# Two-layer mixed-attention backbone with a routed 32-expert feed-forward

A Trainium2 kernel in Tile, and a series of changes to it. Each change is traced through the code, then its result is given.

Each of two layers runs retention, attention and Fourier branches, then routes every token to two of 32 experts; layer 0 covers six 128-token tiles, layer 1 the last four. `norm2` stores normalised tokens in `h2_d[l]` as two 512-wide rows per token and records each token's row code, second-expert offset and weight in `V`. In the expert loop `prep` turns one-hot matmuls into gather and scatter indices and gathers rows into one of three `xgs` buffers, two experts ahead of `block`. `block` handles 64 tokens with TensorE, ScalarE and VectorE work and scatters the result into `y_d[l]`; a second `block` per expert sits under `tc.If(n > 64)`. Slots of the tagged pools and tracked dependencies order this work, except that the scatters are declared independent of one another, and the final loop reads both experts' results for each token through `yv`.

## The inputs

The reference program's inputs, by name, type and shape:

~~~text
x: float32 [1, 512, 1024]
c: float32 [1, 1024]
ctx: float32 [1, 256, 1024]
c_ctx: float32 [1024]
norm_mix: float32 [2, 1024]
norm_ffn: float32 [2, 1024]
w_ada: float32 [2, 1024, 6144]
b_ada: float32 [2, 6144]
w_in: float32 [2, 1024, 6400]
attn_sink: float32 [2, 8]
ret_decay_fwd: float32 [2, 8]
ret_decay_bwd: float32 [2, 8]
w_branch_attn: float32 [2, 512, 1024]
w_branch_fourier: float32 [2, 512, 1024]
w_branch_ret: float32 [2, 512, 1024]
w_out: float32 [2, 1024, 1024]
w_router_group: float32 [2, 1024, 4]
b_router_group: float32 [2, 4]
w_router_expert: float32 [2, 1024, 32]
b_router_expert: float32 [2, 32]
w_exp_gate: float32 [2, 32, 1024, 512]
w_exp_up: float32 [2, 32, 1024, 512]
w_exp_down: float32 [2, 32, 512, 1024]
norm_final: float32 [1024]
~~~

## The kernel

This version passes the check below. Parts that the changes do not touch are left out, as marked.

~~~python
import math
from contextlib import ExitStack
import numpy as np
import concourse.bass as bass
import concourse.tile as tile
from concourse import mybir
from concourse._compat import with_exitstack
F32 = mybir.dt.float32
R32 = mybir.dt.float32r
I32 = mybir.dt.int32
U32 = mybir.dt.uint32
AF = mybir.ActivationFunctionType
OP = mybir.AluOpType
AX = mybir.AxisListType
ET = mybir.EngineType
PSUM = bass.MemoryType.PSUM
DRAM = bass.MemoryType.DRAM
D = 1024
NT = 6
T = 768
NE = 32
NEG = -1.0e30
BIG = 4194304.0
# ... lines 24 to 27 left out
def bcast_rows(ap_row, n):
    return bass.AP(tensor=ap_row.tensor, offset=ap_row.offset, ap=[[0, 128], [1, n]])
def bmid(ap, n):
    return ap.unsqueeze(1).broadcast_to([ap.shape[0], n, ap.shape[1]])
def blast(ap, n):
    k = len(ap.shape)
    return ap.unsqueeze(k).broadcast_to(list(ap.shape) + [n])
@with_exitstack
def tile_backbone(ctx: ExitStack, tc: tile.TileContext, a: dict, out: bass.AP, stop=None, dbg=None):
    nc = tc.nc
    PE, ACT, DVE, POOL, SP = nc.tensor, nc.scalar, nc.vector, nc.gpsimd, nc.sync
    big = ctx.enter_context(tc.tile_pool(name="big", bufs=10))
    raws = ctx.enter_context(tc.tile_pool(name="raws", bufs=4))
    hls = ctx.enter_context(tc.tile_pool(name="hls", bufs=3))
    w2 = ctx.enter_context(tc.tile_pool(name="w2", bufs=8))
    cst = ctx.enter_context(tc.tile_pool(name="cst", bufs=1))
    sm = ctx.enter_context(tc.tile_pool(name="sm", bufs=2))
    psmm = ctx.enter_context(tc.tile_pool(name="psmm", bufs=3, space=PSUM))
    pssc = ctx.enter_context(tc.tile_pool(name="pssc", bufs=2, space=PSUM))
    pstr = ctx.enter_context(tc.tile_pool(name="pstr", bufs=2, space=PSUM))
    psov = ctx.enter_context(tc.tile_pool(name="psov", bufs=1, space=PSUM))
    drp = ctx.enter_context(tc.tile_pool(name="drp", bufs=1, space=DRAM))
    cnt = [0]
    def nm(s):
        cnt[0] += 1
        return f"{s}_{cnt[0]}"
    def chunk(name, dtype=F32):
        return big.tile([128, 4096], dtype, name=nm(name), tag="c16")
    def W2(name, n=512, dtype=F32):
        return w2.tile([128, n], dtype, name=nm(name), tag="w2")
    def ps(pool, tag):
        return pool.tile([128, 512], F32, name=nm(tag), tag=tag)
    def psm():
        return ps(psmm, "mm")
    def pss():
        return ps(pssc, "sc")
    def pst():
        return ps(pstr, "tr")
    def pso():
        return ps(psov, "ov")
    def small(n, name, dtype=F32, bufs=2):
        return sm.tile([128, n], dtype, name=nm(name), tag=name, bufs=bufs)
    def const(n, name, src=None, dtype=F32):
        t = cst.tile([128, n], dtype, name=name)
        if src is not None:
            SP.dma_start(t, src)
        return t
    mod_d = drp.tile([2, 2, 6144], F32, name="mod_d")
    h2_d = [drp.tile([2 * n, 512], F32, name=f"h2_d{n}") for n in (768, 512)]
    y_d = [drp.tile([4 * n, 512], F32, name=f"y_d{n}") for n in (768, 512)]
    x_d = drp.tile([512, 1024], F32, name="x_d")
    ident = const(128, "ident", a["ident"])
    iota1 = const(128, "iota1", bcast_rows(a["iota"][0:1, 0:128], 128))
    iota0 = const(32, "iota0", bcast_rows(a["iota"][1:2, 0:32], 32))
    tri = const(128, "tri", a["tri"])
    ones = const(128, "ones")
    DVE.memset(ones, 1.0)
    mhalf = const(16, "mhalf")
    DVE.memset(mhalf, -0.5)
    tok2 = const(NT, "tok2", a["tok2"])
    hbm2 = const(1, "hbm2", a["hbm2"])
    cs = cst.tile([128, 8 * 32], F32, name="cs", tag="V_")
# ... lines 90 to 93 left out
    def rsqrt(dst, src, n):
        POOL.tensor_tensor(dst, src, mhalf[:, 0:n], op=OP.pow)
    def ada_bank(l, q):
        acc = pso()
        for k2 in range(4):
            w = chunk("wada")
            SP.dma_start(w, a["w_ada"][l, q, k2])
            for kk in range(2):
                kc = k2 * 2 + kk
                for c in range(4):
                    o = (kk * 4 + c) * 512
                    PE.matmul(acc[c * 32:c * 32 + 32, :], cs3[:, kc, :], w[:, o:o + 512],
                              start=kc == 0, stop=kc == 7, skip_group_check=True)
        b = W2("bada")
        SP.dma_start(b, a["b_ada"][l, q])
        row = W2("arow")
        DVE.tensor_tensor(row, acc, b, op=OP.add)
        if q != 1:
            m = W2("amul")
            SP.dma_start(m, a["mrow"][l, q // 2])
            ad = W2("aadd")
            SP.dma_start(ad, a["cadd"][q // 2])
            DVE.tensor_tensor(row, row, ad, op=OP.add)
# ... lines 117 to 132 left out
    def ada_rows(l, q):
        row = ada_bank(l, q)
        for c in range(4):
            o = (q * 4 + c) * 512
            SP.dma_start(mod_d[l, :, o:o + 512], row[c * 32:c * 32 + 2, :])
    def mod_bcast(dst, l, st, which):
        SP.dma_start(dst, bcast_rows(mod_d[l, st:st + 1, which * 1024:which * 1024 + 1024], 1024))
    def split_load(src):
        r = raws.tile([128, 512], F32, name=nm("raw"), tag="raw")
        SP.dma_start(r, src)
        hl = hls.tile([128, 2, 512], R32, name=nm("hl"), tag="hl")
        ACT.copy(hl[:, 0], r)
        DVE.tensor_tensor(hl[:, 1], r, hl[:, 0].bitcast(F32), op=OP.subtract)
        return hl
    def split_to(dh, dl, src):
        ACT.copy(dh, src)
        DVE.tensor_tensor(dl, src, dh.bitcast(F32), op=OP.subtract)
    def make_h(l, xt_l, xt_c):
        a1, b1 = ab[l]
        hH, hL, hC = chunk("hH", R32), chunk("hL", R32), chunk("hC", R32)
        hH3 = hH.rearrange("p (k n) -> p k n", k=8)
        hL3 = hL.rearrange("p (k n) -> p k n", k=8)
        hC4 = hC.rearrange("p (w k n) -> p w k n", w=2, k=8)
        for seg, (xt, n, st) in enumerate(((xt_l, 4, 0), (xt_c, 2, 1))):
            for kc in range(8):
                t = pst()
                for i in range(n):
                    PE.transpose(t[:, i * 128:i * 128 + 128], xt[:, i, kc * 128:kc * 128 + 128], ident)
                f = W2("hf", n * 128)
                j = st * 8 + kc
                ACT.activation(f, t[:, 0:n * 128], AF.Identity, bias=b1[:, j:j + 1], scale=a1[:, j:j + 1])
                if seg == 0:
                    dh, dl = hH3[:, kc, :], hL3[:, kc, :]
                else:
                    dh, dl = hC4[:, 0, kc, :], hC4[:, 1, kc, :]
                DVE.tensor_copy(dh, f)
                DVE.tensor_tensor(dl, f, dh.bitcast(F32), op=OP.subtract)
        lat = (hH3, hL3, 512)
        cx = (hC4[:, 0], hC4[:, 1], 256)
        return lat, cx
    def proj(l, ft, segs):
        w = [split_load(a["w_in"][l, ft, hh]).rearrange("p w (k c) -> p w k c", k=4) for hh in range(2)]
        res = [psm() for _ in segs]
        for hh in range(2):
            for o, (h, lo, n) in zip(res, segs):
                for k in range(4):
                    kc = hh * 4 + k
                    wh, wl = w[hh][:, 0, k, :], w[hh][:, 1, k, :]
                    PE.matmul(o[:, 0:n], wh, h[:, kc, :], start=kc == 0, stop=False)
                    PE.matmul(o[:, 0:n], wh, lo[:, kc, :], start=False, stop=False)
                    PE.matmul(o[:, 0:n], wl, h[:, kc, :], start=False, stop=kc == 7)
        return [o[:, 0:n] for o, (_, _, n) in zip(res, segs)]
    SWAP = [(i + 16) % 32 for i in range(32)]
    def rot(dst, p, cos, sin):
        s = W2("shuf")
        DVE.tensor_tensor(dst, p, cos, op=OP.mult)
        DVE.stream_shuffle(s, p, SWAP)
        POOL.tensor_tensor(s, s, sin, op=OP.mult)
        POOL.tensor_tensor(dst, dst, s, op=OP.add)
    def to_tokens(dst, src, segs):
        for lo, n in segs:
            t = pst()
            for i in range(n):
                PE.transpose(t[:, i * 128:i * 128 + 128], src(lo + i), ident)
            ACT.copy(dst[:, lo:lo + n, :], t[:, 0:n * 128].rearrange("p (i c) -> p i c", i=n))
    def log_sigmoid(dst, x, n, tag):
        e, z, z2, p = (small(n, f"ls{i}{tag}") for i in range(4))
        DVE.tensor_scalar(e, x, -1.0, None, op0=OP.mult)
        DVE.tensor_tensor(e, e, x, op=OP.max)
# ... lines 202 to 204 left out
        DVE.tensor_tensor(z, z, e, op=OP.mult)
        DVE.tensor_tensor(z2, z, z, op=OP.mult)
        DVE.tensor_scalar(p, z2, 1.0 / 17, 1.0 / 15, op0=OP.mult, op1=OP.add)
        for k in (13, 11, 9, 7, 5, 3, 1):
            DVE.tensor_tensor(p, p, z2, op=OP.mult)
            DVE.tensor_scalar(p, p, 1.0 / k, None, op0=OP.add)
        DVE.tensor_tensor(p, p, z, op=OP.mult)
        DVE.tensor_scalar(z, x, 0.0, None, op0=OP.min)
        DVE.scalar_tensor_tensor(dst, p, -2.0, z, op0=OP.mult, op1=OP.add)
    def layer(l, xt_l, xt_c):
        full = l == 0
        TL = [0, 1, 2, 3, 4, 5] if full else [2, 3, 4, 5]
        TN = len(TL) * 128
        lat, cx = make_h(l, xt_l, xt_c)
        both = [cx, lat]
        qsegs = both if full else [lat]
        csl, lsl = slice(0, 256), slice(256, 768)
        t1 = chunk("t1")
        SP.dma_start(t1[:, 0:T1_KA], a["t1"])
        CA, SA = t1[:, T1_CA:T1_CA + 512], t1[:, T1_SA:T1_SA + 512]
        CR, SR = t1[:, T1_CR:T1_CR + 512], t1[:, T1_SR:T1_SR + 512]
        mask = t1[:, T1_MASK:T1_MASK + 384]
        ka = t1[:, T1_KA:T1_KA + 768]
        va = t1[:, T1_VA:T1_VA + 768].rearrange("p (t c) -> p t c", t=6)
        misc = chunk("misc")
        dec = small(16, "dec")
        SP.dma_start(dec, bcast_rows(a["dec"][l:l + 1], 16))
        lg = cst.tile([128, 16], F32, name=f"lg{l}", tag="lg")
        log_sigmoid(lg, dec, 16, "a")
        decp = small(8, "decp")
        for hf in range(2):
            src = a["decp"][l, hf:hf + 1]
            SP.dma_start(decp[hf * 64:hf * 64 + 64, :],
                         bass.AP(tensor=src.tensor, offset=src.offset, ap=[[0, 64], [1, 8]]))
        lgp = cst.tile([128, 8], F32, name=f"lgp{l}", tag="lgp")
        log_sigmoid(lgp, decp, 8, "b")
        t3 = W2("t3")
        SP.dma_start(t3, a["t3"])
        E1, E2 = t3[:, T3_E1:T3_E1 + 128], t3[:, T3_E2:T3_E2 + 128]
        Dt = misc[:, 0:1024].rearrange("p (h i) -> p h i", h=8)
        XI = misc[:, 1024:2048].rearrange("p (g d i) -> p g d i", g=4, d=2)
# ... lines 246 to 254 left out
        g128 = cst.tile([128, 8], F32, name=f"g128{l}", tag="g128")
        ACT.activation(g128, lgp, AF.Exp, scale=128.0)
        Z = cst.tile([128, 16], F32, name=f"Z{l}", tag="Z")
        zc = small(2, "zc")
        SP.dma_start(zc, a["zc"])
        DVE.tensor_scalar(Z[:, 0:8], lg[:, 0:8], zc[:, 0:1], None, op0=OP.mult)
# ... lines 261 to 263 left out
        sink = cst.tile([128, 8], F32, name=f"sink{l}", tag="sink")
# ... lines 265 to 267 left out
        def o_tiles(b):
            oT[b] = chunk("o" + b, R32).rearrange("p (w g n) -> p w g n", w=2, g=4)
            if full:
                if b == "A":
                    octx[b] = octx["R2"][:, 1]
                else:
                    octx[b + "2"] = chunk("oc" + b, R32).rearrange("p (b w g n) -> p b w g n", b=2, w=2, g=4)
                    octx[b] = octx[b + "2"][:, 0]
        def ret_proj(p):
# ... lines 277 to 288 left out
            pc, pl = proj(l, p * 4 + 2, both)
            vc, vl = W2("vc", 256), W2("vl")
            ACT.copy(vc, pc)
            ACT.copy(vl, pl)
            to_tokens(vtok, lambda i: (vc[:, i * 128:i * 128 + 128] if i < 2 else vl[:, (i - 2) * 128:(i - 1) * 128]),
                      ((0, 2), (2, 4)))
            for (o, seg) in zip(proj(l, p * 4 + 3, qsegs), ([csl, lsl] if full else [lsl])):
                s = W2("sig", seg.stop - seg.start)
                ACT.activation(s, o, AF.Sigmoid)
                DVE.tensor_tensor(sgr[:, seg], o, s, op=OP.mult)
            return k, q, vtok, sgr, ktok
        def ret_chain(p, st):
# ... lines 301 to 303 left out
            SD = rb[:, 1536:3072].rearrange("p (h t i) -> p h t i", h=2, t=6)
# ... lines 305 to 309 left out
            for d in range(2):
                POOL.tensor_tensor(qx[:, d, qs].rearrange("p (t i) -> p t i", t=nt),
                                   q[:, qs].rearrange("p (t i) -> p t i", t=nt),
                                   bmid(XI[:, p, d, :], nt), op=OP.mult)
# ... lines 314 to 347 left out
            oo = [pss(), pss()]
            for t in TL:
                ts = slice(t * 128, t * 128 + 128)
                dirs = [d for d in range(2) if (t, d) not in ((0, 0), (1, 1))]
                for h in range(2):
                    PE.matmul(oo[h][:, t * 64:t * 64 + 64], SD[:, h, t, :], vtok[:, t, h * 64:h * 64 + 64],
                              start=True, stop=False, skip_group_check=True)
                for d in dirs:
                    for h in range(2):
                        hs = slice(h * 64, h * 64 + 64)
                        PE.matmul(oo[h][:, t * 64:t * 64 + 64], qx[hs, d, ts], St[hs, t, d, :],
                                  start=False, stop=d == dirs[-1], skip_group_check=True)
            n = len(TL)
            t0 = TL[0]
            cen = rb[:, 1536:1536 + 768].rearrange("p (t h e) -> p t h e", t=6, h=2)[:, t0:6]
            sq = rb[:, 2304:2304 + 768].rearrange("p (t h e) -> p t h e", t=6, h=2)[:, t0:6]
            mu = small(2 * n, "mu")
            mu3 = mu.rearrange("p (t h) -> p t h", h=2)
            for h in range(2):
                ov = oo[h][:, t0 * 64:384].rearrange("p (t e) -> p t e", t=n)
                DVE.tensor_reduce(mu3[:, :, h], ov, axis=AX.X, op=OP.add, negate=True)
            DVE.tensor_scalar(mu, mu, 1.0 / 64, None, op0=OP.mult)
# ... lines 370 to 389 left out
        def att_q(g, aq):
            r = proj(l, 18 + g, qsegs)
            rot(aq[:, g * 768 + 256:g * 768 + 768], r[-1], CA, SA)
            if full:
                ACT.copy(aq[:, g * 768:g * 768 + 256], r[0])
        def att(g, aq, aa, abt):
            q = aq[:, g * 768:g * 768 + 768]
            def one(qt, par, osb, oi):
                S = aa[:, par * 1280:par * 1280 + 1280].rearrange("p (h n) -> p h n", h=2)
                PT = abt[:, par * 1280:par * 1280 + 1280].rearrange("p (h i q) -> p h i q", h=2, i=5)
# ... lines 400 to 439 left out
                W = nl * 128 + 256
# ... lines 441 to 478 left out
        def fou_proj(g, fa):
            fu = fa[:, 0:768]
            for o, seg in zip(proj(l, 22 + g, qsegs), ([csl, lsl] if full else [lsl])):
                ACT.copy(fu[:, seg], o)
        def fou(g, fa, t2):
            fu = fa[:, 0:768]
            AB = fa[:, 768:768 + 1536].rearrange("p (t c) -> p t c", t=6)
            CF = t2[:, T2_CF:T2_CF + 256]
            LT = t2[:, T2_LAT:T2_LAT + 2064].rearrange("p (t w n) -> p t w n", t=4, w=2)
            CT = t2[:, T2_CTX:T2_CTX + 1024].rearrange("p (t w n) -> p t w n", t=2, w=2)
            for t0 in range(TL[0], 6, 2):
                o = pss()
                for i in range(2):
                    t = t0 + i
                    PE.matmul(o[:, i * 256:i * 256 + 256], fu[:, t * 128:t * 128 + 128], CF, start=True, stop=True)
                ACT.copy(AB[:, t0:t0 + 2, :], o.rearrange("p (t c) -> p t c", t=2))
            if full:
                o = pss()
# ... lines 497 to 502 left out
            for w, dst in ((0, e), (1, o)):
                for t in range(4):
                    PE.matmul(dst[:, 0:258], AB[:, 2 + t, w * 128:w * 128 + 128], LT[:, t, w, :], start=t == 0, stop=t == 3)
            es = W2("es", 258)
            ACT.copy(es, e[:, 0:258])
            f = W2("ff")
            DVE.tensor_tensor(f[:, 0:257], es[:, 0:257], o[:, 0:257], op=OP.subtract)
            DVE.tensor_tensor(f[:, 257:512], es[:, 255:0:-1], o[:, 255:0:-1], op=OP.add)
# ... lines 511 to 513 left out
        for p in range(4):
# ... lines 515 to 518 left out
            if p == 3:
# ... lines 520 to 522 left out
                pc, pl = proj(l, 17, both)
                vc, vl = W2("vac", 256), W2("val")
                ACT.copy(vc, pc)
                ACT.copy(vl, pl)
# ... lines 527 to 564 left out
        for bi, b in enumerate("RAF"):
# ... lines 566 to 570 left out
            for d in range(8):
# ... lines 572 to 574 left out
                for gps, (o, n, yacc) in zip(gp, srcs):
                    sg = W2("sg", n)
                    ACT.activation(sg, gps, AF.Sigmoid)
                    p = psm()
                    for k in range(4):
                        PE.matmul(p[:, 0:n], w[:, 0, k, :], o[:, 0, k, :], start=k == 0, stop=False)
                        PE.matmul(p[:, 0:n], w[:, 0, k, :], o[:, 1, k, :], start=False, stop=False)
                        PE.matmul(p[:, 0:n], w[:, 1, k, :], o[:, 0, k, :], start=False, stop=k == 3)
                    y = yacc[:, d, 0:n]
                    if bi == 0:
                        DVE.tensor_tensor(y, sg, p[:, 0:n], op=OP.mult)
                    else:
                        DVE.tensor_tensor(sg, sg, p[:, 0:n], op=OP.mult)
                        POOL.tensor_tensor(y, y, sg, op=OP.add)
                    if bi == 2:
                        if n == 512:
# ... lines 591 to 593 left out
        xl = chunk("xl").rearrange("p (t c) -> p t c", t=4)
        x2 = chunk("xg")
        xc = x2[:, 0:2048].rearrange("p (t c) -> p t c", t=2)
        g1 = x2[:, 2048:4096].rearrange("p (s c) -> p s c", s=2)
# ... lines 598 to 608 left out
        wr = cst.tile([128, 8, 40], F32, name=f"wr{l}", tag="wr")
        SP.dma_start(wr, a["w_r"][l])
        br = cst.tile([128, 40], F32, name=f"br{l}", tag="br")
        SP.dma_start(br, bcast_rows(a["b_r"][l:l + 1], 40))
        P1 = cst.tile([128, NT, NE], F32, name=f"P1_{l}", tag="P1_")
        V = cst.tile([128, NT, NE, 3], F32, name=f"V_{l}", tag="V_")
        Ms = cst.tile([128, NE], F32, name=f"Ms_{l}", tag="Ms_")
        DVE.memset(Ms, 0.0)
        def xtile(t):
            return xc[:, t, :] if t < 2 else xl[:, t - 2, :]
        hb = [None]
        def norm2(t):
            st = 1 if t < 2 else 0
            x = xtile(t)
            i = (t - TL[0]) % 2
            if i == 0:
                hb[0] = chunk("hb")
            h2 = hb[0][:, i * 2048:i * 2048 + 1024]
            hT = hb[0][:, i * 2048 + 1024:i * 2048 + 2048]
            ss = small(1, "ss")
            ACT.activation(hT, x, AF.Square, accum_out=ss)
            DVE.tensor_scalar(ss, ss, 1.0 / D, 1e-6, op0=OP.mult, op1=OP.add)
            rsqrt(ss, ss, 1)
            DVE.scalar_tensor_tensor(h2, x, ss, m2[:, 0, st], op0=OP.mult, op1=OP.mult)
            POOL.tensor_tensor(h2, h2, m2[:, 1, st], op=OP.add)
            r0 = (t - TL[0]) * 256
            SP.dma_start(h2_d[l][r0:r0 + 256, :].rearrange("(p h) c -> p (h c)", h=2), h2)
            for hf in range(2):
                tp = pst()
                for k in range(4):
                    PE.transpose(tp[:, k * 128:k * 128 + 128], h2[:, hf * 512 + k * 128:hf * 512 + k * 128 + 128], ident)
                ACT.copy(hT[:, hf * 512:hf * 512 + 512], tp)
            rp = pso()
            for k in range(8):
                PE.matmul(rp[:, 0:40], hT[:, k * 128:k * 128 + 128], wr[:, k, :], start=k == 0, stop=k == 7)
            lgt = small(40, "lgt")
            DVE.tensor_tensor(lgt, rp[:, 0:40], br, op=OP.add)
            g8, gi, gf = small(8, "g8"), small(8, "gi", U32), small(1, "gf")
            DVE.max(g8, lgt[:, 0:8])
            DVE.max_index(gi, g8, lgt[:, 0:8])
            DVE.tensor_copy(gf, gi[:, 0:1])
            ng, se, e4 = small(1, "ng"), small(1, "se"), small(4, "e4")
            DVE.tensor_scalar(ng, g8[:, 0:1], -1.0, None, op0=OP.mult)
            ACT.activation(e4, lgt[:, 0:4], AF.Exp, bias=ng, accum_out=se)
            pen = small(4, "pen")
            DVE.tensor_scalar(pen, iota0[:, 0:4], gf, -1.0, op0=OP.is_equal, op1=OP.add)
            DVE.tensor_scalar(pen, pen, -NEG, None, op0=OP.mult)
            lm = small(32, "lm")
            DVE.tensor_tensor(lm.rearrange("p (g e) -> p g e", g=4), lgt[:, 8:40].rearrange("p (g e) -> p g e", g=4),
                              blast(pen, 8), op=OP.add)
            m8, mi, mf = small(8, "m8"), small(8, "mi", U32), small(2, "mf")
            DVE.max(m8, lm)
            DVE.max_index(mi, m8, lm)
            DVE.tensor_copy(mf, mi[:, 0:2])
            oh1, oh2 = small(32, "oh1"), small(32, "oh2")
            DVE.tensor_scalar(oh1, iota0, mf[:, 0:1], None, op0=OP.is_equal)
            DVE.tensor_scalar(oh2, iota0, mf[:, 1:2], None, op0=OP.is_equal)
            M = small(32, "M")
            DVE.tensor_tensor(M, oh1, oh2, op=OP.add)
            pp = pso()
            PE.matmul(pp[:, 0:32], tri, M, start=True, stop=False)
            PE.matmul(pp[:, 0:32], ones, Ms, start=False, stop=True)
            DVE.scalar_tensor_tensor(P1[:, t, :], pp[:, 0:32], 1.0, M, op0=OP.add, op1=OP.mult)
            DVE.tensor_tensor(Ms, Ms, M, op=OP.add)
            n0, e2, wa, wb = small(1, "n0"), small(1, "e2"), small(1, "wa"), small(1, "wb")
            DVE.tensor_scalar(n0, m8[:, 0:1], -1.0, None, op0=OP.mult)
            ACT.activation(e2, m8[:, 1:2], AF.Exp, bias=n0)
            DVE.scalar_tensor_tensor(wa, e2, 1.0, se, op0=OP.add, op1=OP.mult)
            DVE.reciprocal(wa, wa)
            DVE.tensor_tensor(wb, wa, e2, op=OP.mult)
            DVE.tensor_copy(V[:, t, :, 0], tok2[:, t - TL[0]:t - TL[0] + 1].broadcast_to([128, 32]))
            DVE.tensor_scalar(V[:, t, :, 1], oh2, 2.0 * TN, None, op0=OP.mult)
            DVE.tensor_scalar(V[:, t, :, 2], oh1, wa, None, op0=OP.mult)
            DVE.scalar_tensor_tensor(V[:, t, :, 2], oh2, wb, V[:, t, :, 2], op0=OP.mult, op1=OP.add)
        for qd in range(4):
            wq = chunk("wq", R32).rearrange("p (w k c) -> p w k c", w=2, k=8)
            for k2 in range(4):
                r = raws.tile([128, 512], F32, name=nm("raw"), tag="raw")
                SP.dma_start(r, a["w_out"][l, qd, k2])
                r3 = r.rearrange("p (k c) -> p k c", k=2)
                ACT.copy(wq[:, 0, k2 * 2:k2 * 2 + 2, :], r3)
                DVE.tensor_tensor(wq[:, 1, k2 * 2:k2 * 2 + 2, :], r3, wq[:, 0, k2 * 2:k2 * 2 + 2, :].bitcast(F32), op=OP.subtract)
            for t in TL:
                if t < 2:
                    H, Lo, tsl = yC[:, 0], yC[:, 1], slice(t * 128, t * 128 + 128)
# ... lines 694 to 696 left out
                for k in range(8):
                    PE.matmul(p[:, 0:256], H[:, k, tsl], wq[:, 0, k, :], start=k == 0, stop=False)
                    PE.matmul(p[:, 0:256], Lo[:, k, tsl], wq[:, 0, k, :], start=False, stop=False)
                    PE.matmul(p[:, 0:256], H[:, k, tsl], wq[:, 1, k, :], start=False, stop=k == 7)
                tmp = W2("yo", 256)
                cs_ = slice(qd * 256, qd * 256 + 256)
                DVE.tensor_tensor(tmp, p[:, 0:256], g1[:, 1 if t < 2 else 0, cs_], op=OP.mult)
                POOL.tensor_tensor(xtile(t)[:, cs_], xtile(t)[:, cs_], tmp, op=OP.add)
                if qd == 3:
                    norm2(t)
        if dbg is not None and stop == f"x{l}":
            SP.dma_start(dbg[0, :, 0:4096], xl.rearrange("p t c -> p (t c)"))
            if full:
                SP.dma_start(dbg[1, :, 0:2048], xc.rearrange("p t c -> p (t c)"))
            SP.dma_start(dbg[2, :, 0:192], P1.rearrange("p t e -> p (t e)"))
            SP.dma_start(dbg[2, :, 192:768], V.rearrange("p t e w -> p (t e w)"))
            return None
        pc = pso()
        PE.matmul(pc[:, 0:32], ones, Ms, start=True, stop=True)
        ci = cst.tile([128, 32], I32, name=f"ci{l}", tag="ci")
        DVE.tensor_copy(ci, pc[:, 0:32])
        NP = len(TL)
        t0 = TL[0]
        NX = 3
        xgs = [hls.tile([128, 2, 512], F32, name=nm("xg"), tag="hl") for _ in range(NX)]
        for x_ in xgs:
            POOL.memset(x_, 0.0)
        rows = NP * 256
        h2v = h2_d[l]
        engs = [ET.PE, ET.Activation, ET.DVE, ET.Pool]
        def slots(ohs, Ve, nb):
            ip = pso()
            for b in range(nb):
                for i in range(NP):
                    for h in range(2):
                        PE.matmul(ip[h * 64:h * 64 + 64, b * 4:b * 4 + 3], ohs[b][:, i * 64:i * 64 + 64], Ve(t0 + i),
                                  start=i == 0, stop=i == NP - 1, skip_group_check=True)
            iv = ip[:, 0:nb * 4].rearrange("p (b w) -> p b w", b=nb)
            e0, gfl = small(nb, "e0"), small(nb, "gfl")
            gd, ws = small(2 * nb, "gd", I32, bufs=6), small(nb, "wsl", bufs=6)
            gi, di = gd[:, 0:nb], gd[:, nb:2 * nb]
            DVE.tensor_scalar(e0, iv[:, :, 0], 0.0, BIG, op0=OP.is_equal, op1=OP.mult)
            DVE.scalar_tensor_tensor(gfl, iv[:, :, 0], hbm2, e0, op0=OP.add, op1=OP.add)
            DVE.tensor_copy(gi, gfl)
            DVE.tensor_tensor(di, gfl, iv[:, :, 1], op=OP.add)
            DVE.tensor_copy(ws, iv[:, :, 2])
            return gi, di, ws
        def prep(e):
            ohs = []
            for b in range(2):
                oh = W2("oh", NP * 64)
                DVE.tensor_tensor(oh.rearrange("p (t s) -> p t s", t=NP), bmid(iota1[:, b * 64:b * 64 + 64], NP),
                                  blast(P1[:, t0:6, e], 64), op=OP.is_equal)
                ohs.append(oh)
            gi, di, ws = slots(ohs, lambda t: V[:, t, e, :], 2)
            xg = xgs[e % NX]
            for b in range(2):
                POOL.indirect_dma_start(out=xg[:, b, :], out_offset=None, in_=h2v,
                                        in_offset=bass.IndirectOffsetOnAxis(ap=gi[:, b:b + 1], axis=0),
                                        bounds_check=2 * TN - 1, oob_is_err=False)
            return xg, di, ws
        scat = []
        def block(xg, di, ws, wg, wd):
            tp = pst()
            for j in range(4):
                PE.transpose(tp[:, j * 128:j * 128 + 128], xg[:, j * 128:j * 128 + 128], ident)
            xT = W2("xT")
            xv = xT.rearrange("p (h j s) -> p h j s", h=2, j=4)
            tv = tp.rearrange("p (j h s) -> p h j s", j=4, h=2)
            ACT.copy(xv[:, 0], tv[:, 0])
            DVE.tensor_copy(xv[:, 1], tv[:, 1])
            p1 = psm()
            for k in range(8):
                w = wg[k // 4][:, (k % 4) * 1024:(k % 4) * 1024 + 1024]
                for h in range(2):
                    PE.matmul(p1[h * 64:h * 64 + 64, :], xT[:, k * 64:k * 64 + 64], w[:, h * 512:h * 512 + 512],
                              start=k == 0, stop=k == 7, skip_group_check=True)
            sg = W2("act", 256)
            ACT.activation(sg, p1[:, 0:256], AF.Silu)
            DVE.tensor_tensor(sg, sg, p1[:, 256:512], op=OP.mult)
            tp = pst()
            for j in range(2):
                PE.transpose(tp[:, j * 128:j * 128 + 128], sg[:, j * 128:j * 128 + 128], ident)
            aT = W2("aT", 256)
            DVE.tensor_copy(aT, tp[:, 0:256])
            p2 = psm()
            for k in range(4):
                hf, j = k // 2, k % 2
                for h in range(2):
                    PE.matmul(p2[h * 64:h * 64 + 64, :], aT[:, j * 128 + hf * 64:j * 128 + hf * 64 + 64],
                              wd[:, k * 1024 + h * 512:k * 1024 + h * 512 + 512],
                              start=k == 0, stop=k == 3, skip_group_check=True)
            y = raws.tile([128, 512], F32, name=nm("y"), tag="raw")
            ACT.activation(y, p2, AF.Copy, scale=ws)
            s = POOL.indirect_dma_start(out=y_d[l], out_offset=bass.IndirectOffsetOnAxis(ap=di, axis=0),
                                        in_=y, in_offset=None, bounds_check=4 * TN - 1, oob_is_err=False)
            for o in scat:
                tc.declare_no_dep(s.ins, o.ins, reason="each row of y is one slot's")
            scat.append(s)
        def wload(e):
            wg = [chunk("wg"), chunk("wg")]
            for i in range(2):
                SP.dma_start(wg[i], a["w_gu"][l, e, i])
            wd = chunk("wd")
            SP.dma_start(wd, a["w_d"][l, e])
            return wg, wd
        pre = [prep(0), prep(1)]
        for e in range(NE):
            wg, wd = wload(e)
            xg, di, ws = pre.pop(0)
            if e + 2 < NE:
                pre.append(prep(e + 2))
            block(xg[:, 0, :], di[:, 0:1], ws[:, 0:1], wg, wd)
            n = nc.values_load(ci[0:1, e:e + 1], engines=engs, min_val=0, max_val=TN)
            with tc.If(n > 64):
                block(xg[:, 1, :], di[:, 1:2], ws[:, 1:2], wg, wd)
        g2 = x2[:, 2048:4096].rearrange("p (s c) -> p s c", s=2)
        for st in range(2 if full else 1):
            mod_bcast(g2[:, st], l, st, 5)
        yv = y_d[l].rearrange("(k r h) c -> r k (h c)", k=2, h=2)
        ssn = small(8, "ssn")
        for t in TL:
            i = (t - t0) % 2
            if i == 0:
                yb = chunk("yb").rearrange("p (i k c) -> p i k c", i=2, k=2)
            SP.dma_start(yb[:, i], yv[(t - t0) * 128:(t - t0) * 128 + 128])
            x = xtile(t)
            s = yb[:, i, 0]
            DVE.tensor_tensor(s, s, yb[:, i, 1], op=OP.add)
            POOL.tensor_tensor(s, s, g2[:, 1 if t < 2 else 0], op=OP.mult)
            DVE.tensor_tensor(x, x, s, op=OP.add)
            if full and t >= 2:
                SP.dma_start(x_d[(t - 2) * 128:(t - 1) * 128, :], x)
            ACT.activation(yb[:, i, 1], x, AF.Square, accum_out=ssn[:, t:t + 1])
        return xl, xc, ssn, TL
    def scale_x(xl, xc, ssn, TL):
        t0 = TL[0]
        DVE.tensor_scalar(ssn[:, t0:6], ssn[:, t0:6], 1.0 / D, 1e-6, op0=OP.mult, op1=OP.add)
        rsqrt(ssn[:, t0:6], ssn[:, t0:6], 6 - t0)
        for t in TL:
            x = xc[:, t, :] if t < 2 else xl[:, t - 2, :]
            DVE.tensor_scalar(x, x, ssn[:, t:t + 1], None, op0=OP.mult)
# ... lines 839 to 842 left out
    SP.dma_start(xc, a["ctx"].rearrange("(t p) c -> p t c", p=128))
    ssn = small(8, "ssn")
    for t in range(6):
        x = xc[:, t, :] if t < 2 else xl[:, t - 2, :]
# ... lines 847 to 849 left out
    for l in range(2):
        r = layer(l, xl, xc)
        if r is None:
            return
        xl, xc, ssn, TL = r
        if l == 0:
            scale_x(xl, xc, ssn, TL)
            if stop == "m0":
                SP.dma_start(dbg[0, :, 0:4096], xl.rearrange("p t c -> p (t c)"))
# ... lines 859 to 868 left out
def _consts():
    f = np.float32
    c = {}
    c["ident"] = np.eye(128, dtype=f)
    io = np.zeros((2, 128), f)
    io[0] = np.arange(128) + 1
# ... lines 875 to 877 left out
    t = np.arange(6)[None, :] * 128 + np.arange(128)[:, None]
    c["tok2"] = (2 * (t + 1)).astype(f)
    c["hbm2"] = ((np.arange(128) >= 64).astype(f) - 2)[:, None]
    cadd = np.zeros((2, 128, 512), f)
# ... lines 882 to 888 left out
    def table(p, n):
        inv = (f(10000.0) ** (-np.arange(n, dtype=f) / f(n))).astype(f)
        ang = (p[:, None] * inv[None, :]).astype(f).astype(np.float64)
        return np.cos(ang).T.astype(f), np.sin(ang).T.astype(f)
    (rc, rs), (cc, cs_), (qc, qs) = table(row, 16), table(col, 16), table(pos, 32)
    CA = np.concatenate([rc, rc, cc, cc] * 2)
    SA = np.concatenate([-rs, rs, -cs_, cs_] * 2)
    CR = np.concatenate([qc[:16], qc[:16], qc[16:], qc[16:]] * 2)
    SR = np.concatenate([-qs[:16], qs[:16], -qs[16:], qs[16:]] * 2)
# ... lines 898 to 902 left out
    E2 = np.maximum(i - j, 0)
    xf = np.broadcast_to(np.arange(128)[None, :] + 1, (128, 128))
    xb = np.broadcast_to(128 - np.arange(128)[None, :], (128, 128))
    c["t3"] = np.concatenate([E1, E2, xf, xb], 1).astype(f)
    c["zc"] = np.stack([127 - np.arange(128), np.arange(128)], 1).astype(f)
    def dft(n, m, cols):
        k = (np.arange(n)[:, None] * np.arange(cols)[None, :]) % m
        co, si = np.cos(2 * np.pi * k / m), np.sin(2 * np.pi * k / m)
        si[(2 * k) % m == 0] = 0
        return co, si
# ... lines 913 to 922 left out
def _layout(i):
    f = np.float32
    A = {k: np.asarray(v) for k, v in i.items()}
# ... lines 926 to 941 left out
    QA, KA, VA, QR, KR, VR, GR, FU, GT = 0, 512, 640, 768, 1280, 1792, 2304, 2816, 3328
# ... lines 943 to 986 left out
def build(arrays, stop=None):
# ... lines 988 to 990 left out
    for name, v in arrays.items():
        aps[name] = nc.dram_tensor(f"in_{name}_dram", v.shape, mybir.dt.from_np(v.dtype), kind="ExternalInput").ap()
    out = nc.dram_tensor("out_0_dram", (512, 1024), F32, kind="ExternalOutput").ap()
    dbg = None
    if stop is not None:
        dbg = nc.dram_tensor("dbg", (4, 128, 6144), F32, kind="ExternalOutput").ap()
# ... lines 997 to 999 left out
def kernel(**inputs):
    from concourse.bass_utils import run_bass_kernel_spmd as _run
    arrays = _layout(inputs)
    nc = build(arrays)
    r = _run(nc, [{f"in_{k}_dram": v for k, v in arrays.items()}], core_ids=[0])
    return r.results[0]["out_0_dram"].reshape(1, 512, 1024)
~~~

## The check

Each version is built for the chip and then run in the instruction-level simulator with its race detector on. The run must end, and the outputs must be finite and agree with the reference within bounds. A version can fail by a data race (a PSUM bank conflict among them), a semaphore race, a deadlock, NaN or inf, wrong values, a read of memory that it has not written, or a refusal by the build. The simulator fills memory that was never written with NaN and refuses most reads of bytes that still belong to an earlier tile. Tile gives a tile its slot at its first write; tiles of one tag take their slots in the order in which the code first writes them, while other ready work may be reordered; a deadlock over slots is found when the kernel is built.

## Change 1, to the kernel above

~~~diff
--- before.py
+++ after.py
@@ -65,16 +65,16 @@
         return ps(pstr, "tr")
     def pso():
         return ps(psov, "ov")
-    def small(n, name, dtype=F32, bufs=2):
-        return sm.tile([128, n], dtype, name=nm(name), tag=name, bufs=bufs)
+    def small(n, name, dtype=F32):
+        return sm.tile([128, n], dtype, name=nm(name), tag=name)
     def const(n, name, src=None, dtype=F32):
         t = cst.tile([128, n], dtype, name=name)
         if src is not None:
             SP.dma_start(t, src)
         return t
     mod_d = drp.tile([2, 2, 6144], F32, name="mod_d")
-    h2_d = [drp.tile([2 * n, 512], F32, name=f"h2_d{n}") for n in (768, 512)]
-    y_d = [drp.tile([4 * n, 512], F32, name=f"y_d{n}") for n in (768, 512)]
+    h2_d = [drp.tile([2 * T, 512], F32, name=f"h2_d{l}") for l in range(2)]
+    y_d = [drp.tile([4 * T, 512], F32, name=f"y_d{l}") for l in range(2)]
     x_d = drp.tile([512, 1024], F32, name="x_d")
     ident = const(128, "ident", a["ident"])
     iota1 = const(128, "iota1", bcast_rows(a["iota"][0:1, 0:128], 128))
@@ -214,7 +214,6 @@
     def layer(l, xt_l, xt_c):
         full = l == 0
         TL = [0, 1, 2, 3, 4, 5] if full else [2, 3, 4, 5]
-        TN = len(TL) * 128
         lat, cx = make_h(l, xt_l, xt_c)
         both = [cx, lat]
         qsegs = both if full else [lat]
@@ -631,8 +630,7 @@
             rsqrt(ss, ss, 1)
             DVE.scalar_tensor_tensor(h2, x, ss, m2[:, 0, st], op0=OP.mult, op1=OP.mult)
             POOL.tensor_tensor(h2, h2, m2[:, 1, st], op=OP.add)
-            r0 = (t - TL[0]) * 256
-            SP.dma_start(h2_d[l][r0:r0 + 256, :].rearrange("(p h) c -> p (h c)", h=2), h2)
+            SP.dma_start(h2_d[l][t * 256:t * 256 + 256, :].rearrange("(p h) c -> p (h c)", h=2), h2)
             for hf in range(2):
                 tp = pst()
                 for k in range(4):
@@ -676,8 +674,8 @@
             DVE.scalar_tensor_tensor(wa, e2, 1.0, se, op0=OP.add, op1=OP.mult)
             DVE.reciprocal(wa, wa)
             DVE.tensor_tensor(wb, wa, e2, op=OP.mult)
-            DVE.tensor_copy(V[:, t, :, 0], tok2[:, t - TL[0]:t - TL[0] + 1].broadcast_to([128, 32]))
-            DVE.tensor_scalar(V[:, t, :, 1], oh2, 2.0 * TN, None, op0=OP.mult)
+            DVE.tensor_copy(V[:, t, :, 0], tok2[:, t:t + 1].broadcast_to([128, 32]))
+            DVE.tensor_scalar(V[:, t, :, 1], oh2, 2.0 * T, None, op0=OP.mult)
             DVE.tensor_scalar(V[:, t, :, 2], oh1, wa, None, op0=OP.mult)
             DVE.scalar_tensor_tensor(V[:, t, :, 2], oh2, wb, V[:, t, :, 2], op0=OP.mult, op1=OP.add)
         for qd in range(4):
@@ -718,9 +716,10 @@
         NP = len(TL)
         t0 = TL[0]
         NX = 3
-        xgs = [hls.tile([128, 2, 512], F32, name=nm("xg"), tag="hl") for _ in range(NX)]
-        for x_ in xgs:
-            POOL.memset(x_, 0.0)
+        xgs = [[W2("xg") for _ in range(2)] for _ in range(NX)]
+        for pr_ in xgs:
+            for x_ in pr_:
+                POOL.memset(x_, 0.0)
         rows = NP * 256
         h2v = h2_d[l]
         engs = [ET.PE, ET.Activation, ET.DVE, ET.Pool]
@@ -733,8 +732,7 @@
                                   start=i == 0, stop=i == NP - 1, skip_group_check=True)
             iv = ip[:, 0:nb * 4].rearrange("p (b w) -> p b w", b=nb)
             e0, gfl = small(nb, "e0"), small(nb, "gfl")
-            gd, ws = small(2 * nb, "gd", I32, bufs=6), small(nb, "wsl", bufs=6)
-            gi, di = gd[:, 0:nb], gd[:, nb:2 * nb]
+            gi, di, ws = small(nb, "gidx", I32), small(nb, "didx", I32), small(nb, "wsl")
             DVE.tensor_scalar(e0, iv[:, :, 0], 0.0, BIG, op0=OP.is_equal, op1=OP.mult)
             DVE.scalar_tensor_tensor(gfl, iv[:, :, 0], hbm2, e0, op0=OP.add, op1=OP.add)
             DVE.tensor_copy(gi, gfl)
@@ -751,9 +749,9 @@
             gi, di, ws = slots(ohs, lambda t: V[:, t, e, :], 2)
             xg = xgs[e % NX]
             for b in range(2):
-                POOL.indirect_dma_start(out=xg[:, b, :], out_offset=None, in_=h2v,
+                POOL.indirect_dma_start(out=xg[b], out_offset=None, in_=h2v,
                                         in_offset=bass.IndirectOffsetOnAxis(ap=gi[:, b:b + 1], axis=0),
-                                        bounds_check=2 * TN - 1, oob_is_err=False)
+                                        bounds_check=2 * T - 1, oob_is_err=False)
             return xg, di, ws
         scat = []
         def block(xg, di, ws, wg, wd):
@@ -786,10 +784,10 @@
                     PE.matmul(p2[h * 64:h * 64 + 64, :], aT[:, j * 128 + hf * 64:j * 128 + hf * 64 + 64],
                               wd[:, k * 1024 + h * 512:k * 1024 + h * 512 + 512],
                               start=k == 0, stop=k == 3, skip_group_check=True)
-            y = raws.tile([128, 512], F32, name=nm("y"), tag="raw")
+            y = W2("y")
             ACT.activation(y, p2, AF.Copy, scale=ws)
             s = POOL.indirect_dma_start(out=y_d[l], out_offset=bass.IndirectOffsetOnAxis(ap=di, axis=0),
-                                        in_=y, in_offset=None, bounds_check=4 * TN - 1, oob_is_err=False)
+                                        in_=y, in_offset=None, bounds_check=4 * T - 1, oob_is_err=False)
             for o in scat:
                 tc.declare_no_dep(s.ins, o.ins, reason="each row of y is one slot's")
             scat.append(s)
@@ -806,10 +804,10 @@
             xg, di, ws = pre.pop(0)
             if e + 2 < NE:
                 pre.append(prep(e + 2))
-            block(xg[:, 0, :], di[:, 0:1], ws[:, 0:1], wg, wd)
-            n = nc.values_load(ci[0:1, e:e + 1], engines=engs, min_val=0, max_val=TN)
+            block(xg[0], di[:, 0:1], ws[:, 0:1], wg, wd)
+            n = nc.values_load(ci[0:1, e:e + 1], engines=engs, min_val=0, max_val=T)
             with tc.If(n > 64):
-                block(xg[:, 1, :], di[:, 1:2], ws[:, 1:2], wg, wd)
+                block(xg[1], di[:, 1:2], ws[:, 1:2], wg, wd)
         g2 = x2[:, 2048:4096].rearrange("p (s c) -> p s c", s=2)
         for st in range(2 if full else 1):
             mod_bcast(g2[:, st], l, st, 5)
@@ -819,7 +817,7 @@
             i = (t - t0) % 2
             if i == 0:
                 yb = chunk("yb").rearrange("p (i k c) -> p i k c", i=2, k=2)
-            SP.dma_start(yb[:, i], yv[(t - t0) * 128:(t - t0) * 128 + 128])
+            SP.dma_start(yb[:, i], yv[t * 128:t * 128 + 128])
             x = xtile(t)
             s = yb[:, i, 0]
             DVE.tensor_tensor(s, s, yb[:, i, 1], op=OP.add)
~~~

The change sizes `h2_d` and `y_d` by `T` in both layers with absolute token indices, moves `xgs` and `y` into the `w2` pool, and gives `gidx`, `didx` and `wsl` two slots each. Two things are to be checked: whether the `w2` slots beside the six `xg` tiles suffice for `prep` and `block`, and whether `prep(e + 2)` can obtain its `didx` and `wsl` slots without deadlock.

Pool `w2` has `bufs=8`, and `xgs` with `NX = 3` takes six of its slots. `xgs[e % NX]` is refilled up to expert 31, so the six stay held and two remain. `prep` writes two `oh` tiles, which the matmuls in `slots` release. The unconditional `block` writes `xT`, `act`, `aT` and `y` in turn, and two slots carry that chain. The `block` under `tc.If(n > 64)` is scheduled as one unit whatever `n` will be, and it starts only with slots free for the four `w2` tiles of its body. Two are free.

`didx` and `wsl` have two slots each, filled by `prep(0)` and `prep(1)`. `prep(2)` needs expert 0's pair, which expert 0's conditional body still has to read through `di[:, 1:2]` and `ws[:, 1:2]`. Expert 1's pair waits for `block` of expert 1, whose `xT` follows that body's `xT` in tag order.

The conditional body waits for `xg` slots, those wait for the last experts, and the last experts stand behind the conditional body. The build deadlocks.

Verdict: it deadlocks.

Result: the version deadlocked.

~~~text
DeadlockException: Deadlock detected!
Tile V_1_17359 (needed by I-17867, InstTensorCopy from kernel.py::677) is waiting for a slot of tag 'V_' of pool 'cst' (bufs=1); all of that tag's slots are held by V_0_6682.
Tile hl_2166_13349 (needed by I-13350, InstTensorCopy from kernel.py::144) is waiting for a slot of tag 'hl' of pool 'hls' (bufs=3); all of that tag's slots are held by hl_2157_13278, hl_2159_13283, hl_2164_13344.
Tile raw_2181_13461 (needed by I-13462, InstDMACopy from kernel.py::142) is waiting for a slot of tag 'raw' of pool 'raws' (bufs=4); all of that tag's slots are held by raw_2165_13347, raw_2169_13382, raw_2171_13387, raw_2179_13456.
[cut]
~~~

## Change 2, to the kernel above

~~~diff
--- before.py
+++ after.py
@@ -676,8 +676,8 @@
             DVE.scalar_tensor_tensor(wa, e2, 1.0, se, op0=OP.add, op1=OP.mult)
             DVE.reciprocal(wa, wa)
             DVE.tensor_tensor(wb, wa, e2, op=OP.mult)
-            DVE.tensor_copy(V[:, t, :, 0], tok2[:, t - TL[0]:t - TL[0] + 1].broadcast_to([128, 32]))
-            DVE.tensor_scalar(V[:, t, :, 1], oh2, 2.0 * TN, None, op0=OP.mult)
+            DVE.tensor_copy(V[:, t, :, 0], tok2[:, t:t + 1].broadcast_to([128, 32]))
+            DVE.tensor_scalar(V[:, t, :, 1], oh2, 2.0 * T, None, op0=OP.mult)
             DVE.tensor_scalar(V[:, t, :, 2], oh1, wa, None, op0=OP.mult)
             DVE.scalar_tensor_tensor(V[:, t, :, 2], oh2, wb, V[:, t, :, 2], op0=OP.mult, op1=OP.add)
         for qd in range(4):
~~~

The change fills `V[:, t, :, 0]` from `tok2` at the absolute tile index `t` and sets the second-expert offset in `V[:, t, :, 1]` to `2.0 * T`. Two things are to be checked: whether `di` addresses the rows of `y_d[l]` that `yv` reads in each layer, and whether `gi` addresses the rows of `h2_d[l]` where `norm2` stored those same tokens.

`tok2` holds twice the token number plus 2, and `hbm2` subtracts 2, or 1 from partition 64 up, so `gi` is twice the token plus the half. In layer 0 both edited lines keep their values. In layer 1 `TL` starts at 2, `TN` is 512 and `y_d[1]` has 2048 rows. Tokens now count from 256, so first-expert `di` spans rows 512 to 1535. Second-expert `di` adds 1536 and spans 2048 to 3071, all above `bounds_check=4 * TN - 1`, which is 2047, so those writes are dropped. For `t` = 2, `yv` reads rows 0–255 and 1024–1279 into `yb`. No scatter writes rows 0–255, so half of that load is NaN.

`norm2` stores layer 1 at `r0 = (t - TL[0]) * 256`, rows 0 to 1023, while `gi` asks for 512 to 1535. Tiles 2 and 3 fetch the rows of tiles 4 and 5. Tiles 4 and 5 exceed the bound 1023 and leave finite old contents in `xg`. That second fault gives wrong but finite numbers, so the unwritten `y_d[1]` rows are met first.

Verdict: it produces NaN or inf.

Result: the version produced NaN or inf.

~~~text
NonfiniteError: y_d512_91 has 131072 nan elements, 50%
~~~

## Change 3, to the kernel above

~~~diff
--- before.py
+++ after.py
@@ -65,8 +65,8 @@
         return ps(pstr, "tr")
     def pso():
         return ps(psov, "ov")
-    def small(n, name, dtype=F32, bufs=2):
-        return sm.tile([128, n], dtype, name=nm(name), tag=name, bufs=bufs)
+    def small(n, name, dtype=F32):
+        return sm.tile([128, n], dtype, name=nm(name), tag=name)
     def const(n, name, src=None, dtype=F32):
         t = cst.tile([128, n], dtype, name=name)
         if src is not None:
@@ -733,8 +733,7 @@
                                   start=i == 0, stop=i == NP - 1, skip_group_check=True)
             iv = ip[:, 0:nb * 4].rearrange("p (b w) -> p b w", b=nb)
             e0, gfl = small(nb, "e0"), small(nb, "gfl")
-            gd, ws = small(2 * nb, "gd", I32, bufs=6), small(nb, "wsl", bufs=6)
-            gi, di = gd[:, 0:nb], gd[:, nb:2 * nb]
+            gi, di, ws = small(nb, "gidx", I32), small(nb, "didx", I32), small(nb, "wsl")
             DVE.tensor_scalar(e0, iv[:, :, 0], 0.0, BIG, op0=OP.is_equal, op1=OP.mult)
             DVE.scalar_tensor_tensor(gfl, iv[:, :, 0], hbm2, e0, op0=OP.add, op1=OP.add)
             DVE.tensor_copy(gi, gfl)
@@ -786,7 +785,7 @@
                     PE.matmul(p2[h * 64:h * 64 + 64, :], aT[:, j * 128 + hf * 64:j * 128 + hf * 64 + 64],
                               wd[:, k * 1024 + h * 512:k * 1024 + h * 512 + 512],
                               start=k == 0, stop=k == 3, skip_group_check=True)
-            y = raws.tile([128, 512], F32, name=nm("y"), tag="raw")
+            y = W2("y")
             ACT.activation(y, p2, AF.Copy, scale=ws)
             s = POOL.indirect_dma_start(out=y_d[l], out_offset=bass.IndirectOffsetOnAxis(ap=di, axis=0),
                                         in_=y, in_offset=None, bounds_check=4 * TN - 1, oob_is_err=False)
~~~

The change replaces the six-slot `gd` and `wsl` tiles with separate two-slot `gidx`, `didx` and `wsl` tiles, and takes `y` from `w2` instead of `raws`. Two things are to be checked: whether `prep(e + 2)` can obtain its `didx` and `wsl` slots given that `block` still reads the earlier ones, and whether `w2` can serve `y` alongside `oh`, `xT`, `act` and `aT` without deadlock.

`prep(0)` and `prep(1)` fill the two slots of `didx` and of `wsl`. `prep(2)` is written ahead of `block` of expert 0, yet tag order does not put that `block`'s first writes behind `didx` and `wsl`, which are tags of their own here. Its `di` and `ws` wait for expert 0's tiles, which that `block` and the `tc.If(n > 64)` body read last. Meanwhile `prep(2)` holds its `ip`, the one `ov` slot; `block` draws PSUM only from `psm()` and `pst()`, so expert 0's blocks proceed and free its `didx` and `wsl`. `gidx` is freed sooner, by the gather.

In `w2` the order is `oh` twice, then `xT`, `act`, `aT`, `y` for each `block`. The matmuls in `slots` release `oh` once `ip` is free, and `ip` waits for the previous `ip` to be read, which waits at most for blocks of older experts, whose `w2` tiles come earlier. `xT` ends at the `p1` matmuls, `act` at its transposes, `aT` at the `p2` matmuls and `y` at its scatter; none of these needs a later `w2` tile. `xgs` lives in `hls`, so all eight slots drain, and the four that the conditional body uses become free.

Verdict: it passes the check.

Result: the version passed the check.

## Change 4, to the kernel above

~~~diff
--- before.py
+++ after.py
@@ -786,10 +786,10 @@
                     PE.matmul(p2[h * 64:h * 64 + 64, :], aT[:, j * 128 + hf * 64:j * 128 + hf * 64 + 64],
                               wd[:, k * 1024 + h * 512:k * 1024 + h * 512 + 512],
                               start=k == 0, stop=k == 3, skip_group_check=True)
-            y = raws.tile([128, 512], F32, name=nm("y"), tag="raw")
+            y = W2("y")
             ACT.activation(y, p2, AF.Copy, scale=ws)
             s = POOL.indirect_dma_start(out=y_d[l], out_offset=bass.IndirectOffsetOnAxis(ap=di, axis=0),
-                                        in_=y, in_offset=None, bounds_check=4 * TN - 1, oob_is_err=False)
+                                        in_=y, in_offset=None, bounds_check=4 * T - 1, oob_is_err=False)
             for o in scat:
                 tc.declare_no_dep(s.ins, o.ins, reason="each row of y is one slot's")
             scat.append(s)
~~~

The change takes `y` in `block` from the `w2` pool instead of `raws` and sets the scatter's `bounds_check` to `4 * T - 1` in both layers. Two things are to be checked: whether `w2` can serve `y` alongside `oh`, `xT`, `act` and `aT` without deadlock, and whether every `di` value that the bound admits names a row inside `y_d[l]` in layer 1.

`w2` has eight slots and `xgs` is kept in `hls`, so no `w2` tile lives across the expert loop. `prep` writes two `oh` tiles, released by the matmuls in `slots`; their `ip` is emptied by VectorE into `gd` and `wsl`, which have six slots each, so expert e+2 reuses the slot of expert e−4. In `block`, `xT` ends at the `p1` matmuls, `act` at its transposes, `aT` at the `p2` matmuls and `y` at its scatter. None waits for a later `w2` tile. The `tc.If(n > 64)` body uses four slots, and eight drain free.

In layer 1 `y_d[1]` has 2048 rows, while `4 * T - 1` is 3071. A filled slot has `gi` from 0 to 1023, since `tok2` is taken at `t - TL[0]`, and `V[:, t, :, 1]` adds 0 or 1024, so `di` ends at 2047. An empty slot has an exact zero in `iv[:, :, 0]`, so `e0` is `BIG` and `di` is 4194302 or 4194303, which the bound drops. No value falls between 2048 and 3071. In layer 0 `TN` equals `T`.

Verdict: it passes the check.

Result: the version passed the check.

## Change 5, to the kernel above

~~~diff
--- before.py
+++ after.py
@@ -73,8 +73,8 @@
             SP.dma_start(t, src)
         return t
     mod_d = drp.tile([2, 2, 6144], F32, name="mod_d")
-    h2_d = [drp.tile([2 * n, 512], F32, name=f"h2_d{n}") for n in (768, 512)]
-    y_d = [drp.tile([4 * n, 512], F32, name=f"y_d{n}") for n in (768, 512)]
+    h2_d = [drp.tile([2 * T, 512], F32, name=f"h2_d{l}") for l in range(2)]
+    y_d = [drp.tile([4 * T, 512], F32, name=f"y_d{l}") for l in range(2)]
     x_d = drp.tile([512, 1024], F32, name="x_d")
     ident = const(128, "ident", a["ident"])
     iota1 = const(128, "iota1", bcast_rows(a["iota"][0:1, 0:128], 128))
~~~

The change allocates `h2_d` and `y_d` with `T`-based row counts for both layers and names them by layer index. Two things are to be checked: whether the rows that `gi` gathers from `h2_d[l]` are those that `norm2` wrote, and whether the `k` split of `y_d[l]` in `yv` matches the `2.0 * TN` offset that `di` carries in each layer.

`norm2` stores tile `t` at `r0 = (t - TL[0]) * 256`, which in layer 1 is rows 0 to 1023 of the 1536 that `h2_d[1]` now has. `V[:, t, :, 0]` takes `tok2` at `t - TL[0]`, and with `hbm2` the gather index is twice the relative token plus the half, again 0 to 1023, under `bounds_check=2 * TN - 1`. The gather matches, and the extra rows of `h2_d[1]` are never read.

`y_d[1]` now has 3072 rows, so the rearrange `"(k r h) c -> r k (h c)"` with `k=2, h=2` gives 768 values of `r` and starts `k` = 1 at row 1536. `di` still adds `2.0 * TN`, 1024 in layer 1, and the bound is 2047, so scatters fill rows 0 to 2047 only. In layer 0 both offsets are 1536. In layer 1, for `t` = 2 and 3, the `k` = 1 reads cover rows 1536 to 2047: written, but with the second-expert results of tiles 4 and 5. For `t` = 4 the `k` = 1 read covers rows 2048 to 2303, which nothing wrote, so that half of the `yb` load is NaN.

Verdict: it produces NaN or inf.

Result: the version produced NaN or inf.

~~~text
NonfiniteError: y_d1_91 has 131072 nan elements, 50%
~~~

## Change 6, on top of change 3

~~~diff
--- before.py
+++ after.py
@@ -73,8 +73,8 @@
             SP.dma_start(t, src)
         return t
     mod_d = drp.tile([2, 2, 6144], F32, name="mod_d")
-    h2_d = [drp.tile([2 * n, 512], F32, name=f"h2_d{n}") for n in (768, 512)]
-    y_d = [drp.tile([4 * n, 512], F32, name=f"y_d{n}") for n in (768, 512)]
+    h2_d = [drp.tile([2 * T, 512], F32, name=f"h2_d{l}") for l in range(2)]
+    y_d = [drp.tile([4 * T, 512], F32, name=f"y_d{l}") for l in range(2)]
     x_d = drp.tile([512, 1024], F32, name="x_d")
     ident = const(128, "ident", a["ident"])
     iota1 = const(128, "iota1", bcast_rows(a["iota"][0:1, 0:128], 128))
@@ -214,7 +214,6 @@
     def layer(l, xt_l, xt_c):
         full = l == 0
         TL = [0, 1, 2, 3, 4, 5] if full else [2, 3, 4, 5]
-        TN = len(TL) * 128
         lat, cx = make_h(l, xt_l, xt_c)
         both = [cx, lat]
         qsegs = both if full else [lat]
@@ -676,8 +675,8 @@
             DVE.scalar_tensor_tensor(wa, e2, 1.0, se, op0=OP.add, op1=OP.mult)
             DVE.reciprocal(wa, wa)
             DVE.tensor_tensor(wb, wa, e2, op=OP.mult)
-            DVE.tensor_copy(V[:, t, :, 0], tok2[:, t - TL[0]:t - TL[0] + 1].broadcast_to([128, 32]))
-            DVE.tensor_scalar(V[:, t, :, 1], oh2, 2.0 * TN, None, op0=OP.mult)
+            DVE.tensor_copy(V[:, t, :, 0], tok2[:, t:t + 1].broadcast_to([128, 32]))
+            DVE.tensor_scalar(V[:, t, :, 1], oh2, 2.0 * T, None, op0=OP.mult)
             DVE.tensor_scalar(V[:, t, :, 2], oh1, wa, None, op0=OP.mult)
             DVE.scalar_tensor_tensor(V[:, t, :, 2], oh2, wb, V[:, t, :, 2], op0=OP.mult, op1=OP.add)
         for qd in range(4):
@@ -718,9 +717,10 @@
         NP = len(TL)
         t0 = TL[0]
         NX = 3
-        xgs = [hls.tile([128, 2, 512], F32, name=nm("xg"), tag="hl") for _ in range(NX)]
-        for x_ in xgs:
-            POOL.memset(x_, 0.0)
+        xgs = [[W2("xg") for _ in range(2)] for _ in range(NX)]
+        for pr_ in xgs:
+            for x_ in pr_:
+                POOL.memset(x_, 0.0)
         rows = NP * 256
         h2v = h2_d[l]
         engs = [ET.PE, ET.Activation, ET.DVE, ET.Pool]
@@ -750,9 +750,9 @@
             gi, di, ws = slots(ohs, lambda t: V[:, t, e, :], 2)
             xg = xgs[e % NX]
             for b in range(2):
-                POOL.indirect_dma_start(out=xg[:, b, :], out_offset=None, in_=h2v,
+                POOL.indirect_dma_start(out=xg[b], out_offset=None, in_=h2v,
                                         in_offset=bass.IndirectOffsetOnAxis(ap=gi[:, b:b + 1], axis=0),
-                                        bounds_check=2 * TN - 1, oob_is_err=False)
+                                        bounds_check=2 * T - 1, oob_is_err=False)
             return xg, di, ws
         scat = []
         def block(xg, di, ws, wg, wd):
@@ -788,7 +788,7 @@
             y = W2("y")
             ACT.activation(y, p2, AF.Copy, scale=ws)
             s = POOL.indirect_dma_start(out=y_d[l], out_offset=bass.IndirectOffsetOnAxis(ap=di, axis=0),
-                                        in_=y, in_offset=None, bounds_check=4 * TN - 1, oob_is_err=False)
+                                        in_=y, in_offset=None, bounds_check=4 * T - 1, oob_is_err=False)
             for o in scat:
                 tc.declare_no_dep(s.ins, o.ins, reason="each row of y is one slot's")
             scat.append(s)
@@ -805,10 +805,10 @@
             xg, di, ws = pre.pop(0)
             if e + 2 < NE:
                 pre.append(prep(e + 2))
-            block(xg[:, 0, :], di[:, 0:1], ws[:, 0:1], wg, wd)
-            n = nc.values_load(ci[0:1, e:e + 1], engines=engs, min_val=0, max_val=TN)
+            block(xg[0], di[:, 0:1], ws[:, 0:1], wg, wd)
+            n = nc.values_load(ci[0:1, e:e + 1], engines=engs, min_val=0, max_val=T)
             with tc.If(n > 64):
-                block(xg[:, 1, :], di[:, 1:2], ws[:, 1:2], wg, wd)
+                block(xg[1], di[:, 1:2], ws[:, 1:2], wg, wd)
         g2 = x2[:, 2048:4096].rearrange("p (s c) -> p s c", s=2)
         for st in range(2 if full else 1):
             mod_bcast(g2[:, st], l, st, 5)
@@ -818,7 +818,7 @@
             i = (t - t0) % 2
             if i == 0:
                 yb = chunk("yb").rearrange("p (i k c) -> p i k c", i=2, k=2)
-            SP.dma_start(yb[:, i], yv[(t - t0) * 128:(t - t0) * 128 + 128])
+            SP.dma_start(yb[:, i], yv[t * 128:t * 128 + 128])
             x = xtile(t)
             s = yb[:, i, 0]
             DVE.tensor_tensor(s, s, yb[:, i, 1], op=OP.add)
~~~

The change sizes `h2_d` and `y_d` by `T`, uses absolute tile indices for `tok2` and `yv`, replaces `TN` with `T`, and makes `xgs` six `w2` tiles. Two things are to be checked: whether the `w2` slots beside `xgs` suffice for `prep` and `block`, and whether the rows `gi` selects in `h2_d[l]` are those `norm2` writes at `r0` for the same tokens.

`xgs` takes six of the eight `w2` slots, and `xgs[e % NX]` is reused until expert 31. Two slots remain. They carry the two `oh` tiles of each of `prep(0)`, `prep(1)` and `prep(2)`, which the matmuls in `slots` release, and then the chain `xT`, `act`, `aT`, `y` of expert 0's first `block`. The second `block` sits under `tc.If(n > 64)`, one scheduling unit that starts only with slots free for the four `w2` tiles of its body. Six are held, two are free. Later `w2` tiles follow that body in tag order, so experts 29 to 31 never run and never free `xg`. `didx` of `prep(2)` is stuck too: expert 0's tile awaits the same body, and expert 1's awaits a later `block`. The circle closes in layer 0.

In layer 1 `norm2` still writes `h2_d[1]` at `r0`, rows 0 to 1023, while absolute `tok2` makes `gi` 512 to 1535. Tiles 2 and 3 would fetch other tokens, and tiles 4 and 5 unwritten rows. That is a second fault, but the deadlock stops the build before anything runs.

Verdict: it deadlocks.

Result: the version deadlocked.

~~~text
DeadlockException: Deadlock detected!
Tile V_1_17359 (needed by I-17867, InstTensorCopy from kernel.py::678) is waiting for a slot of tag 'V_' of pool 'cst' (bufs=1); all of that tag's slots are held by V_0_6682.
Tile hl_2166_13349 (needed by I-13350, InstTensorCopy from kernel.py::144) is waiting for a slot of tag 'hl' of pool 'hls' (bufs=3); all of that tag's slots are held by hl_2157_13278, hl_2159_13283, hl_2164_13344.
Tile raw_2181_13461 (needed by I-13462, InstDMACopy from kernel.py::142) is waiting for a slot of tag 'raw' of pool 'raws' (bufs=4); all of that tag's slots are held by raw_2165_13347, raw_2169_13382, raw_2171_13387, raw_2179_13456.
[cut]
~~~
